# A change to a kernel

A Trainium2 kernel in raw Bass. Each change is traced through the code before it is run; then its result is given, and at the end why.

## The inputs

From the reference program:

~~~python
D_MODEL = 1024
BATCH = 1
SEQ = 512
DEPTH = 2
GRID_W = 64
CTX_LEN = 256
HEAD_DIM = 64
ROPE_BASE = 10000.0
EPS = 1e-6
NEG_INF = -1e30
ATTN_SCALE = HEAD_DIM ** -0.5
Q_BLOCK = 128
CHUNK = 128
A_GROUPS = 4
A_GROUP_DIM = 128
A_WIDTH = A_GROUPS * A_GROUP_DIM
B_HEADS = 4
B_QK_WIDTH = 2 * B_HEADS * HEAD_DIM
B_V_DIM = 2 * HEAD_DIM
B_V_WIDTH = B_HEADS * B_V_DIM
KV_START = 2 * A_WIDTH + B_QK_WIDTH
EVEN_IN = 2 * A_WIDTH + 2 * B_QK_WIDTH + B_V_WIDTH
EVEN_OUT = A_WIDTH + B_V_WIDTH
C_HEADS = 16
C_KV_HEADS = 4
C_GROUP = C_HEADS // C_KV_HEADS
WINDOW = 128
C_Q_WIDTH = C_HEADS * HEAD_DIM
C_KV_WIDTH = C_KV_HEADS * HEAD_DIM
C_IN = C_Q_WIDTH + 2 * C_KV_WIDTH
FFN_HIDDEN = ((8 * D_MODEL + 3 * 256 - 1) // (3 * 256)) * 256
N_EVEN = (DEPTH + 1) // 2
N_ODD = DEPTH // 2
ALPHA = (2 * DEPTH) ** 0.25
BETA = (8 * DEPTH) ** -0.25
LN_EPS = 1e-6
D_FF = ((math.ceil(8 * D_MODEL / 3) + 255) // 256) * 256
RWKV_HEAD = 64
D_A = 3 * D_MODEL // 4
H_A = D_A // RWKV_HEAD
def setup_inputs(seed=0):
    out = dict(first_inputs(seed))
    for name, value in second_inputs(seed + 1).items():
        if name != "x":
            out[name + "_2"] = value
    return out
def setup_inputs(seed=0):
    import zlib
    import numpy as np
    out = dict(_drawn_inputs(seed))
    spreads = {}
    factors = {'norm1_g': 8.0,
     'norm2_g': 6.718,
     'sgu_b': 3.604,
     'diff_lq1': 200.0,
     'diff_lk1': 4.423,
     'diff_lq2': 4.447,
     'diff_subln_g': 8.0,
     'odd_sink': 8.0,
     'final_g': 2.812,
     'ctx_2': 14.806,
     'ada_b_2': 5.44,
     'ev_w2_2': 8.0,
     'ev_a0_2': 8.0,
     'ev_a2_2': 6.339,
     'ev_k_k_2': 170.932,
     'ev_k_a_2': 6.936,
     'ev_r_k_2': 3.054,
     'ev_lnx_g_2': 200.0,
     'ev_lnx_b_2': 200.0,
     'ev_pool_scale_2': 37.187,
     'od_rpb_2': 64.0}
    for name, (base, spread) in spreads.items():
        noise = np.random.default_rng([zlib.crc32(name.encode()), seed]).standard_normal(out[name].shape)
        drawn = base * np.exp(spread * noise) if base else spread * noise
        out[name] = __import__('jax').numpy.asarray(drawn.astype(out[name].dtype))
    for name, factor in factors.items():
        out[name] = (out[name] * factor).astype(out[name].dtype)
    return out
~~~

## The kernel

This version passes the check below. Parts that the changes do not touch are left out, as marked.

~~~python
import math
from contextlib import ExitStack
import concourse.bass as bass
from concourse import mybir
F32 = mybir.dt.float32
F32R = mybir.dt.float32r
ALU = mybir.AluOpType
ACT = mybir.ActivationFunctionType
AX = mybir.AxisListType
P = 128
D = 1024
KC = D // P
LAT, CTX = 512, 256
TOK = LAT + CTX
HEAD = 64
# ... lines 16 to 20 left out
RING = 4
# ... lines 22 to 26 left out
SCALE = HEAD ** -0.5
# ... lines 28 to 46 left out
ROWCOL = {"lam": 0, "sink": 256, "sgu_b": 272}
NROWS = 784
class Stage:
    def __init__(self, k, name):
        self.k, self.name = k, name
    def __enter__(self):
        k = self.k
        self.ids = list(k.sem_pools[k.stage_no % 2])
        self.clear = k.sem_pools[(k.stage_no + 1) % 2] if k.stage_no else None
# ... lines 56 to 61 left out
    def sem(self, name):
        s = self.k.nc.alloc_semaphore(f"{self.name}_{self.k.stage_no}_{name}", num=self.ids.pop(0))
        self.mine.append(s)
        return s
    def sb(self, name, shape, dtype=F32):
        return self.k.tmp.enter_context(self.k.nc.sbuf_tensor(f"{self.name}_{self.k.stage_no}_{name}", shape, dtype))
    def clear_last(self, pool):
        if self.clear:
            pool.drain()
            pool.sem_clear(range(self.clear[0], self.clear[-1] + 1))
# ... lines 72 to 75 left out
class Feed:
    def __init__(self, k, plan, ring, name):
        self.plan, self.at = plan, 0
        self.ring = ring
        self.landed = [k.nc.alloc_semaphore(f"{name}_landed{s}") for s in range(RING)]
# ... lines 81 to 90 left out
        before = self.base[stage][slot] + sum(1 for e in pattern[:j] if e[0] == slot)
        return slot, before, sum(1 for e in pattern if e[0] == slot)
    def issue(self, sp, stage, i, ahead=None, only=None):
        for j, (slot, src, mul, off) in enumerate(self.plan[stage][2]):
# ... lines 95 to 103 left out
            sp.dma_start(self.ring[:, slot, 0:w], t).then_inc(self.landed[slot], 16)
    def program(self, sp, side=None):
        s = self.at
        n = self.plan[s][1]
        self.issue(sp, s, 0, ahead=False)
# ... lines 109 to 119 left out
    def wait(self, pe, i, j):
        slot, before, per = self.count(self.at, j)
        pe.wait_ge(self.landed[slot], 16 * per * i + 16 * (before + 1))
# ... lines 123 to 126 left out
        slot, before, per = self.count(self.at, j)
        eng.wait_ge(self.used[slot], per * i + before + 1)
class Split:
    def __init__(self, k, st, slots, width=KC * P):
# ... lines 131 to 133 left out
        self.products, self.high_ready = st.sem("products"), st.sem("high_ready")
    def start(self, pe):
        pe.sem_inc(self.products, self.slots)
    def entry(self, i, j, base):
        return len(self.k.feed.plan[self.k.feed.at][2]) * i + base + j
    def write_high(self, act, i, j, base=0):
        feed = self.k.feed
        slot, before, per = feed.count(feed.at, j)
        w = feed.plan[feed.at][2][j][1].shape[2]
        act.wait_ge(feed.landed[slot], 16 * per * i + 16 * (before + 1))
        act.wait_ge(self.products, self.entry(i, j, base) + 1)
# ... lines 145 to 147 left out
        slot, before, per = feed.count(feed.at, j)
# ... lines 149 to 153 left out
        feed = self.k.feed
        slot, before, per = feed.count(feed.at, j)
        pe.wait_ge(feed.used[slot], per * i + before + 1)
        return j % self.slots
    def wait_done(self, eng, i, j, base=0):
        eng.wait_ge(self.products, self.entry(i, j, base) + 1 + self.slots)
    def products_of(self, pe, dst, weights, values, first=True, last=True):
        pairs = ((0, 0), (0, 1), (1, 0))
        for n, (a, b) in enumerate(pairs):
            mm = pe.matmul(dst, weights[a], values[b], start=first and n == 0, stop=last and n == 2)
        return mm
class ModulationProducts:
    def __init__(self, k, st, names):
        self.k, self.names = k, names
        self.vec = st.sb("mod_vec", [P, KC, 32])
        self.pick4, self.pick = st.sb("mod_pick4", [P, 4, 2]), st.sb("mod_pick", [P, 2])
        self.zeroed, self.vec_ready = st.sem("mod_zeroed"), st.sem("mod_vec_ready")
        self.pick_landed, self.pick_ready = st.sem("mod_pick_landed"), st.sem("mod_pick_ready")
    def load(self, sp):
        picked = self.k.io["ident"].rearrange("p (q r) -> p q r", q=4)[:, :, 0:2]
        sp.dma_start(self.pick4[:, :, :], picked).then_inc(self.pick_landed, 16)
    def scalar(self, act):
        act.wait_ge(self.zeroed, 1)
        for s, name in enumerate(self.names):
# ... lines 178 to 184 stand in the diff
        dve.drain()
        dve.tensor_tensor(self.pick[:, :], self.pick4[:, 0, :], self.pick4[:, 2, :], ALU.add).then_inc(self.pick_ready, 1)
    def product(self, pe, acc, c, weights):
        q = c % 4
        return pe.matmul(acc[32 * q:32 * q + 32, :], self.vec[:, c, :], weights, start=c < 4, stop=c >= 4)
    def turn(self, pe, bank, at, rows, n):
        return pe.matmul(bank[:, bass.ds(at, 2)], rows[:, n * P:(n + 1) * P], self.pick[:, :], start=True, stop=True)
class SideModulation:
    def __init__(self, k, st, names, groups=6 * D // 512, bank=6, at=0):
        self.k, self.groups = k, groups
        self.products = ModulationProducts(k, st, names)
        self.rows = st.sb("side_rows", [P, 512])
        self.rows_copied, self.turned = st.sem("side_rows_copied"), st.sem("side_turned")
        self.bank, self.acc = k.ps[:, bank, at:at + 8 * groups], k.ps[:, 7, :]
    def accumulate_tiles(self, pe, group, slots):
        side = self.k.side
        if group == 0:
            pe.wait_ge(self.products.vec_ready, 1)
        else:
            pe.wait_ge(self.rows_copied, group)
        for j in slots:
            slot = side.wait(pe, group, j)
            for c in range(KC):
                mm = self.products.product(pe, self.acc[:, j * P:(j + 1) * P], c, side.ring[:, slot, c * P:(c + 1) * P])
            side.done(mm, j)
    def accumulate(self, pe, i, group):
        side = self.k.side
        if isinstance(group, int) and group == 0:
            pe.wait_ge(self.products.vec_ready, 1)
        else:
            pe.wait_ge(self.rows_copied, group)
        for j in range(4):
            slot = side.wait(pe, i, j)
            for b in range(2):
                mm = self.products.product(pe, self.acc, 2 * j + b, side.ring[:, slot, 512 * b:512 * b + 512])
            side.done(mm, j)
    def copy(self, dve, i, group):
# ... lines 222 to 224 left out
        dve.tensor_copy(self.rows[:, :], self.acc).then_inc(self.rows_copied, 1)
    def copy_by_scalar(self, act, group):
# ... lines 227 to 229 left out
        act.activation(self.rows[:, :], self.acc, ACT.Copy).then_inc(self.rows_copied, 1)
    def turn(self, pe, group):
        pe.wait_ge(self.rows_copied, group + 1)
        if isinstance(group, int) and group == 0:
            pe.wait_ge(self.products.pick_ready, 1)
        for n in range(4):
            mm = self.products.turn(pe, self.bank, 8 * group + 2 * n, self.rows, n)
        mm.then_inc(self.turned, 1)
# ... lines 238 to 246 left out
def program(nc, io, out):
    k = K()
    k.nc = nc
    k.io = io
    k.stage_no = 0
    with ExitStack() as ctx:
        def sb(name, shape):
            return ctx.enter_context(nc.sbuf_tensor(name, shape, F32))
# ... lines 255 to 279 left out
        with mixer(k, True, TOK, (4, TOK, 4, 512)):
            with ExitStack() as k.tmp:
                gating_mlp(k)
            project_in(k, "diff_in", DIFF_WORK, 5, TOK, rope=True)
# ... lines 284 to 288 left out
        with mixer(k, True, 0, (8, LAT, 2, 256)):
            project_in(k, "window_in", WINDOW_WORK, 6, LAT, rope=True,
# ... lines 291 to 350 left out
def entry_tiles(work):
    return [tile for kind, tiles, *_ in work for tile in tiles]
# ... lines 353 to 413 left out
def modulation(k, c, cc, bias):
    feed = k.feed
    GROUPS = 4
    with ExitStack() as k.tmp, Stage(k, "modulation") as st:
        products = ModulationProducts(k, st, (c, cc))
        rows = st.sb("rows", [P, 2, 512])
# ... lines 420 to 425 left out
        def _(sp):
            products.load(sp)
# ... lines 428 to 432 left out
        def _(act):
            products.scalar(act)
# ... lines 435 to 439 left out
        def _(pe):
            def turn(g):
                pe.wait_ge(rows_copied, g + 1)
                for n in range(4):
                    mm = products.turn(pe, outs, 8 * g + 2 * n, rows[:, g % 2, :], n)
                mm.then_inc(turned, 1)
            pe.wait_ge(products.vec_ready, 1)
            for g in range(GROUPS):
                if g >= 2:
                    pe.wait_ge(rows_copied, g - 1)
                for j in range(RING):
                    slot = feed.wait(pe, g, j)
                    for c_ in range(KC):
                        mm = products.product(pe, acc[:, g % 2, j * P:(j + 1) * P], c_, k.ring[:, slot, c_ * P:(c_ + 1) * P])
                    feed.done(mm, j)
                if g == 1:
                    pe.wait_ge(products.pick_ready, 1)
                if g > 0:
                    turn(g - 1)
# ... lines 459 to 463 left out
            turn(GROUPS - 1)
        @st.block.vector
        def _(dve):
            products.vector(dve)
            for g in range(GROUPS):
# ... lines 469 to 471 left out
                dve.tensor_copy(rows[:, g % 2, :], acc[:, g % 2, :]).then_inc(rows_copied, 1)
# ... lines 473 to 499 left out
    def __init__(self, k, st, tokens, bank, updated, base, squares=None):
# ... lines 501 to 515 left out
class TokenSums:
# ... lines 517 to 521 left out
    def build(self, act):
        act.activation(self.pick[:, :, :], self.k.ones[:, :].unsqueeze(1).to_broadcast([P, 4, P]), ACT.Copy, scale=0.0)
        act.drain()
        for i in range(4):
            rows = slice(32 * i, 32 * i + 32)
            ins = act.activation(self.pick[rows, i, :], self.k.ones[rows, :], ACT.Copy, scale=1.0 / 32)
# ... lines 528 to 548 left out
class NormedStream:
    def __init__(self, k, st, tokens, scale_at, shift_at, gain, offset=None, kept=False, context=False, by_columns=False,
# ... lines 551 to 571 left out
        if context:
            self.landed = st.sem("norm_context_landed")
    def load(self, sp):
        if self.context:
            sp.dma_start(self.k.h[:, :, LAT:TOK], self.k.io["ctx2"]).then_inc(self.landed, 16)
# ... lines 577 to 583 left out
    def gpsimd(self, pool, only=None):
# ... lines 585 to 669 left out
    def vector(self, dve, weights=None):
        if self.offset is not None:
            self.centre(dve)
            dve.wait_ge(self.summed, KC)
        if self.rooted:
            self.prepare(dve)
        else:
            self.factor(dve, self.prepare)
        if weights:
            weights()
        self.apply(dve)
# ... lines 681 to 708 left out
    def apply(self, dve):
        dve.drain()
        if self.context:
            dve.wait_ge(self.landed, 16)
# ... lines 713 to 741 left out
def early_products(k, pe, norm, split, tiles):
    LAG = 2
    for step in range(KC + LAG * (len(tiles) - 1)):
        for low in range(2):
# ... lines 746 to 749 left out
            for n, (e, dst, tokens) in enumerate(tiles):
# ... lines 751 to 765 left out
                if c == KC - 1 and low:
                    mm.then_inc(split.products, 1)
# ... lines 768 to 816 left out
def tile_products(k, pe, i, j, dst, src, tokens, split=None, chunks=range(KC), first=True, last=True):
# ... lines 818 to 827 left out
    if split:
        mm.then_inc(split.products, 1)
    else:
        k.feed.done(mm, j)
def token_products(k, pe, i, j, dst, src, tokens, split):
# ... lines 833 to 839 left out
    mm.then_inc(split.products, 1)
# ... lines 841 to 847 left out
def project_out(k, tokens, gate_at, squares, restore=False):
    with ExitStack() as k.tmp, Stage(k, "project") as st:
# ... lines 850 to 880 left out
        def _(pe):
# ... lines 882 to 900 left out
            mm.then_inc(split.products, 1)
# ... lines 902 to 928 left out
def feed_forward(k, tokens, gate_at, squares, stream, next_c=None, next_bias=None):
    feed, side = k.feed, k.side
    FIRST, UP, DOWN = 2, 4 * (HALF // 2), 8
    with ExitStack() as k.tmp, Stage(k, "feed") as st:
# ... lines 933 to 941 left out
        if next_c:
            side.ring = st.sb("side_ring", [P, SIDE, KC * P])
            sm = SideModulation(k, st, next_c)
# ... lines 945 to 951 left out
        def _(sp):
            if next_c:
                sm.products.load(sp)
# ... lines 955 to 979 left out
        def _(pe):
            split.start(pe)
            for h in range(2):
                (first, _), (up, _), (down, _) = sections(h)
                def chunk(i, p, n):
# ... lines 985 to 988 left out
                    if next_c and isinstance(i, int):
                        sm.accumulate(pe, 0, 6 * h)
                    elif next_c and p == 0:
                        sm.turn(pe, i + 6 * h)
                    elif next_c:
                        sm.accumulate(pe, i, i + (6 * h + 1))
# ... lines 995 to 998 left out
                else:
                    norm.tensor(pe)
                    early_products(k, pe, norm, split, [(0, GATE, tokens), (1, UPR, tokens)])
                    if next_c:
                        sm.accumulate(pe, 0, 0)
# ... lines 1004 to 1008 left out
                if next_c:
                    sm.turn(pe, 6 * h + 5)
# ... lines 1011 to 1019 left out
                mm.then_inc(split.products, 1)
# ... lines 1021 to 1029 left out
        def _(act):
            act.sem_inc(gated, 1)
            for h in range(2):
# ... lines 1033 to 1044 left out
                else:
# ... lines 1046 to 1049 left out
                    if next_c:
                        sm.products.scalar(act)
# ... lines 1052 to 1071 left out
        def _(dve):
            dve.sem_inc(multiplied, 1)
            dve.sem_inc(y_free, 2)
            for h in range(2):
# ... lines 1076 to 1086 left out
                if h == 0:
                    norm.vector(dve, lambda: split.write_low(dve, 0, 0))
                    if next_c:
                        sm.products.vector(dve)
                chunk(0, 0, 0, e)
                if next_c:
                    sm.copy(dve, 0, 6 * h)
# ... lines 1094 to 1096 left out
                with dve.Fori(0, HALF // 2) as i:
                    for p in range(2):
                        chunk(i, p, 2 * i + (p + 1), e1)
                    if next_c:
                        sm.copy(dve, i, i + (6 * h + 1))
# ... lines 1102 to 1111 left out
            if next_c:
                sm.finish(dve, k.mod_next, next_bias)
# ... lines 1114 to 1121 left out
def project_in(k, name, work, slots, q_tokens, rope=False, more=None, stream=None):
# ... lines 1123 to 1125 left out
    for _, tiles, _ in work:
        entries.append(at)
        at += len(tiles)
    features = [n for n, (kind, *_) in enumerate(work) if kind != "v"]
    ranks = {n: f for f, n in enumerate(features)}
    with ExitStack() as k.tmp, Stage(k, name) as st:
# ... lines 1132 to 1134 left out
        if rope:
            rot, cos, sin = constants(k, st, "rot", "cos", "sin")
            tmp = st.sb("rope_tmp", [P, LAT])
            landed, turned, roped = st.sem("constants_landed"), st.sem("turned"), st.sem("roped")
        def place(n):
            kind, _, i = work[n]
# ... lines 1141 to 1144 left out
        def _(sp):
            if rope:
                for dst, const in ((rot, "rot"), (cos, "cos"), (sin, "sin")):
                    sp.dma_start(dst[:, :], k.io[const]).then_inc(landed, 16)
# ... lines 1149 to 1153 left out
            st.clear_last(pool)
            if norm:
                norm.after_split(pool)
                split.write_low(pool, 0, 1)
                norm.gpsimd(pool)
            for e in range(2 if norm else 1, at):
                split.write_low(pool, 0, e)
        @st.block.tensor
        def _(pe):
            def turn(f):
                if f == 0:
                    pe.wait_ge(landed, 48)
                pe.wait_ge(feature_copied, f + 1)
                if f >= 2:
                    pe.wait_ge(roped, f - 1)
                dst, _, _ = place(features[f])
                pe.matmul(turned_bank(f), rot[:, :], dst[:, 0:LAT], start=True, stop=True).then_inc(turned, 1)
            split.start(pe)
            if norm:
                norm.tensor(pe)
                early_products(k, pe, norm, split, [(entries[n], region(k, n), place(n)[1]) for n in range(2)])
            tokens_done = 0
            for n, (kind, tiles, _) in enumerate(work):
                if kind == "v":
                    for e in range(len(tiles)):
# ... lines 1179 to 1184 stand in the diff
                                                 slice(first, first + len(tiles)), split)
                        if t < T - 1:
                            mm.then_inc(values_done, 1)
                        else:
                            mm.then_inc(split.products, len(tiles))
                        tokens_done += 1
                else:
                    f = ranks[n]
                    dst, tokens, _ = place(n)
                    if f >= 2:
                        pe.wait_ge(feature_copied, f - 1)
                    if not (norm and n < 2):
# ... lines 1197 to 1203 stand in the diff
            def refill(n):
                for e in range(entries[n] + slots, min(entries[n] + len(work[n][1]) + slots, at)):
                    split.write_high(act, 0, e)
            if norm:
                norm.scalar(act)
                for e in range(2):
                    split.write_high(act, 0, e)
                norm.high(act)
            for e in range(2 if norm else 0, min(slots, at)):
                split.write_high(act, 0, e)
            groups = 0
            for n, (kind, tiles, first) in enumerate(work):
                last = entries[n] + len(tiles) - 1
                if kind == "v":
                    if norm and norm.kept and not groups:
                        act.wait_ge(norm.keep_done, 1)
                    for t in range(T):
                        if t < T - 1:
                            act.wait_ge(values_done, groups * (T - 1) + t + 1)
                        else:
                            split.wait_done(act, 0, last)
                        bank = 4 + (groups * T + t) % 2
                        act.activation(k.v[:, t, P * first:P * (first + len(tiles))], k.ps[:, bank, 0:P * len(tiles)],
                                       ACT.Copy).then_inc(values_copied, 1)
# ... lines 1228 to 1238 left out
        def _(dve):
# ... lines 1240 to 1245 left out
            if rope:
                dve.wait_ge(landed, 48)
                for f, n in enumerate(features):
# ... lines 1249 to 1257 left out
class PairAttention:
    def __init__(self, k, st, steps, width, lead):
        self.k, self.steps, self.lead = k, steps, lead
        self.narrow = width <= 512
        self.ident, self.ident_landed = st.sb("ident", [P, P]), st.sem("ident_landed")
# ... lines 1263 to 1269 left out
        self.scores_done, self.max_ready, self.exp_done = st.sem("scores_done"), st.sem("max_ready"), st.sem("exp_done")
        self.recip_ready = st.sem("recip_ready")
        self.probs_ready = st.sem("first_probs_ready"), st.sem("second_probs_ready")
        self.turn_done, self.turned_ready = st.sem("turn_done"), st.sem("turned_ready")
        self.values_done, self.out_read = st.sem("values_done"), st.sem("out_read")
    def load(self, sp):
        sp.dma_start(self.ident[:, :], self.k.io["ident"]).then_inc(self.ident_landed, 16)
    def out(self, pair):
        return self.k.ps[:, 6 + pair % 2, 0:LAT]
    def score_area(self, n, s):
        return self.k.ps[:, 2 * s + n % 2, :] if self.narrow else region(self.k, s)
    def turn_area(self, n, s):
        width = P * len(self.steps[n]["blocks"])
        return self.k.ps[:, 4 + s, 0:width] if self.narrow else region(self.k, 2, width)
    def tensor(self, pe):
        k, steps = self.k, self.steps
        before = 2 if self.narrow else 1
        def scores(n):
            step = steps[n]
            if n >= before:
                pe.wait_ge(self.max_ready, 2 * (n - before) + 2)
            for at, (a, b, key) in enumerate(step["parts"]):
                for s in range(2):
                    rows = slice(64 * s, 64 * s + 64)
                    mm = pe.matmul(self.score_area(n, s)[:, a:b], step["q"][rows, :], key[rows, :], start=True, stop=True)
# ... lines 1295 to 1300 stand in the diff
            elif not self.narrow and (n or s):
                pe.wait_ge(self.turned_ready, 2 * n + s)
            for b, at in enumerate(steps[n]["blocks"]):
                block = self.probs[:, n % 2, s, self.lead + at:self.lead + at + P]
                mm = pe.transpose(self.turn_area(n, s)[:, b * P:(b + 1) * P], block, self.ident[:, :])
            mm.then_inc(self.turn_done, 1)
        def values(n):
            step = steps[n]
            pe.wait_ge(self.turned_ready, 2 * n + 2)
            if step["first"] and step["pair"] >= 2:
                pe.wait_ge(self.out_read, step["pair"] - 1)
            tiles = step["values"]
            for b, (tile, rows) in enumerate(tiles):
                for s in range(2):
# ... lines 1315 to 1321 stand in the diff
                scores(n + 1)
            if 1 <= n <= len(steps):
                turn(n - 1, 0)
            if n >= 2:
                values(n - 2)
            if 1 <= n <= len(steps):
                turn(n - 1, 1)
    def prepare(self, dve, n, s, parts, bound=HUGE):
        dve.wait_ge(self.scores_done, 2 * n + s + 1)
        if n:
            dve.wait_ge(self.exp_done, 2 * n + s - 1)
        for m, (a, b, added) in enumerate(parts):
            last = m == len(parts) - 1
            least = self.negmax[:, n % 2, s:s + 1] if last else self.least[:, n % 2, s:s + 1]
            ins = dve.tensor_tensor_reduce(self.scores[:, s, self.lead + a:self.lead + b], self.score_area(n, s)[:, a:b], added,
                                           -1.0, bound, ALU.add, ALU.min, least)
            if last:
                ins.then_inc(self.max_ready, 1)
            else:
                dve.drain()
                bound = least
    def weigh(self, dve, n):
        for s in range(2):
            dve.wait_ge(self.exp_done, 2 * n + s + 1)
            dve.reciprocal(self.recip[:, n % 2, s:s + 1], self.sums[:, n % 2, s:s + 1]).then_inc(self.recip_ready, 1)
# ... lines 1347 to 1383 left out
def gating_mlp(k):
    nc, feed = k.nc, k.feed
    T, G = TOK // P, 4
    with Stage(k, "gating") as st:
# ... lines 1388 to 1391 left out
        rows = st.sb("rows", [P, NROWS])
# ... lines 1393 to 1395 left out
        landed = st.sem("constants_landed")
# ... lines 1397 to 1402 left out
        def _(sp):
            sp.dma_start(wst[:, :, :], k.io["sgu_wt"]).then_inc(landed, 16)
            sp.dma_start(rows[:, :], k.io["rows"].partition_broadcast(P)).then_inc(landed, 16)
# ... lines 1406 to 1417 left out
        def _(pe):
# ... lines 1419 to 1438 left out
            pe.sem_inc(split.products, 4)
            gates(1)
            gates(2)
            pe.wait_ge(landed, 32)
# ... lines 1443 to 1472 left out
        def _(dve):
# ... lines 1474 to 1483 left out
            dve.reciprocal(rstd[:, :, :], rstd[:, :, :])
            dve.drain()
            for g in range(G):
                for t in range(T):
                    part = v[:, t, g * P:(g + 1) * P]
                    ins = dve.tensor_scalar(part, part, mv[:, t, g, 0:1], rstd[:, t, g:g + 1], ALU.subtract, ALU.mult)
                ins.then_inc(normed, 1)
            dve.wait_ge(landed, 32)
            for g in range(G):
                dve.wait_ge(mixed, g + 1)
                bias = rows[:, ROWCOL["sgu_b"] + g * P:ROWCOL["sgu_b"] + (g + 1) * P]
                mo = k.mo[:, g, :]
                dve.tensor_tensor(mo.rearrange("p (t c) -> p t c", t=T), region(k, MIX_REGION[g]).rearrange("p (t c) -> p t c", t=T),
                                  bias.unsqueeze(1).to_broadcast([P, T, P]), ALU.add)
                dve.drain()
                dve.wait_ge(u_ready, g + 1)
                dve.tensor_tensor(mo, mo, u[:, g, :], ALU.mult).then_inc(done, 1)
    feed.at += 1
def diff_attention(k):
    H, T = 4, TOK // P
    N = H * T
    FIRST = 2 * KC
    with Stage(k, "diff") as st:
        side = k.side
# ... lines 1508 to 1514 stand in the diff
        probs = st.sb("probs", [P, 2, 2, TOK])
        mixed = st.sb("mixed", [P, 2, TOK])
        turned = st.sb("turned", [P, 2, TOK])
        negmax = st.sb("negmax", [P, 2, 2])
        sums, ratio = st.sb("sums", [P, 2, N]), st.sb("ratio", [P, 2, 2])
        o, osq = st.sb("o", [P, N, P]), st.sb("osq", [P, T, P])
        squares, scale = st.sb("squares", [P, N]), st.sb("scale", [P, N])
        dots_ready, lam_exp, lam_ready = st.sem("dots_ready"), st.sem("lam_exp"), st.sem("lam_ready")
        scores_done, max_ready, exp_done = st.sem("scores_done"), st.sem("max_ready"), st.sem("exp_done")
        mixed_ready, turn_done, turned_ready = st.sem("mixed_ready"), st.sem("turn_done"), st.sem("turned_ready")
        values_done, out_read, squared = st.sem("values_done"), st.sem("out_read"), st.sem("squared")
        squares_read, scale_ready, root_ready = st.sem("squares_read"), st.sem("scale_ready"), st.sem("root_ready")
        scaled, head_turned, head_read = st.sem("scaled"), st.sem("head_turned"), st.sem("head_read")
        out_area = k.ps[:, 6, 0:P]
        units = []
        for h in range(H):
            for t in range(T):
                keys = [(0, 512), (512, 768)] if t < LAT // P else [(512, 768)]
# ... lines 1533 to 1539 stand in the diff
                side.issue(sp, side.at, g)
        @st.block.gpsimd
        def _(pool):
            st.clear_last(pool)
            for h in range(H):
                pool.wait_ge(out_read, T * (h + 1))
                if h:
                    pool.wait_ge(squares_read, h)
                part = o[:, T * h:T * (h + 1), :]
                pool.tensor_tensor(osq[:, :, :], part, part, ALU.mult).then_inc(squared, 1)
        @st.block.tensor
        def _(pe):
            def scores(n):
                u = units[n]
                if n > 0:
                    pe.wait_ge(max_ready, 2 * n)
                if n >= 5 and n % 3 == 2:
                    sm.turn(pe, (n - 5) // 3)
                for at, (a, b) in enumerate(u["keys"]):
                    for s in range(2):
                        half = slice(64 * s, 64 * s + 64)
                        mm = pe.matmul(region(k, s)[:, a - u["off"]:b - u["off"]], k.q[half, u["h"], u["t"] * P:(u["t"] + 1) * P],
                                       k.key[half, u["h"], a:b], start=True, stop=True)
                        if at == len(u["keys"]) - 1:
                            mm.then_inc(scores_done, 1)
            def turn(n):
                pe.wait_ge(mixed_ready, n + 1)
                if n:
                    pe.wait_ge(turned_ready, n)
                for b in range(units[n]["n"] // P):
                    cols = slice(b * P, (b + 1) * P)
                    mm = pe.transpose(region(k, 2)[:, cols], mixed[:, n % 2, cols], ident[:, :])
                mm.then_inc(turn_done, 1)
# ... lines 1573 to 1583 left out
            for n in range(N + 2):
                if n + 1 < N:
                    scores(n + 1)
                if n == 1:
                    pe.wait_ge(ident_landed, 16)
                if 1 <= n <= N:
                    turn(n - 1)
                if n >= 2:
                    values(n - 2)
                if n == N + 1:
                    sm.turn(pe, sm.groups - 1)
                if 1 <= n < N and n % 3:
                    sm.accumulate_tiles(pe, n // 3, range(0, 2) if n % 3 == 1 else range(2, SIDE))
# ... lines 1597 to 1604 left out
        def _(act):
# ... lines 1606 to 1618 left out
            sm.products.scalar(act)
            for n in range(N + 1):
# ... lines 1621 to 1625 left out
                if n and n % 3 == 0:
                    sm.copy_by_scalar(act, n // 3 - 1)
# ... lines 1628 to 1635 left out
        def _(dve):
            def maxima(n):
                u = units[n]
                for s in range(2):
                    dve.wait_ge(scores_done, 2 * n + s + 1)
                    if n:
                        dve.wait_ge(exp_done, 2 * n + s - 1)
                    dve.tensor_tensor_reduce(scores_out[:, s, 0:u["n"]], region(k, s, u["n"]), none[:, 0:u["n"]], -1.0, HUGE,
                                             ALU.add, ALU.min, negmax[:, n % 2, s:s + 1]).then_inc(max_ready, 1)
            def weigh(n):
                m = n % 2
                dve.wait_ge(exp_done, 2 * n + 2)
                dve.reciprocal(ratio[:, m, 0:1], sums[:, 1, n:n + 1])
                dve.drain()
                dve.scalar_tensor_tensor(out=ratio[:, m, 1:2], in0=sums[:, 0, n:n + 1], scalar=ratio[:, m, 0:1], in1=lam[:, :],
                                         op0=ALU.mult, op1=ALU.mult)
                dve.drain()
            def mix(n):
                u, m = units[n], n % 2
                if n >= 2:
                    dve.wait_ge(turn_done, n - 1)
                dve.scalar_tensor_tensor(out=mixed[:, m, 0:u["n"]], in0=probs[:, m, 1, 0:u["n"]], scalar=ratio[:, m, 1:2],
                                         in1=probs[:, m, 0, 0:u["n"]], op0=ALU.mult, op1=ALU.add).then_inc(mixed_ready, 1)
            def put_out(n):
                dve.wait_ge(values_done, n + 1)
                dve.tensor_copy(o[:, n, :], out_area).then_inc(out_read, 1)
# ... lines 1662 to 1669 stand in the diff
                dve.tensor_tensor_reduce(junk[:, :], rows[:, 128 * j:128 * j + 64], rows[:, 128 * j + 64:128 * j + 128],
                                         1.0, 0.0, ALU.mult, ALU.add, dots[:, j:j + 1])
                dve.drain()
            dve.tensor_scalar(gain[:, :], col(k, "subln"), 1.0 - LAM_INIT, None, ALU.mult).then_inc(dots_ready, 1)
            for n in range(1, N + 1):
                if n < N:
                    maxima(n)
                if n == 1:
                    dve.wait_ge(lam_exp, 1)
                    dve.scalar_tensor_tensor(out=lam[:, :], in0=dots[:, 1:2], scalar=LAM_INIT, in1=dots[:, 0:1],
                                             op0=ALU.subtract, op1=ALU.subtract)
# ... lines 1681 to 1686 stand in the diff
                    add_squares(n // T - 1)
            put_out(N - 2)
            put_out(N - 1)
            add_squares(H - 1)
            sm.finish(dve, k.mod[:, FIRST:6 * KC, :], col(k, "ada_b", FIRST, 6 * KC - FIRST))
            dve.drain()
            dve.scalar_tensor_tensor(out=scale[:, :], in0=sums[:, 0, :], scalar=EPS, in1=sums[:, 0, :], op0=ALU.mult, op1=ALU.mult)
            dve.drain()
            dve.scalar_tensor_tensor(out=scale[:, :], in0=squares[:, :], scalar=1.0 / P, in1=scale[:, :],
                                     op0=ALU.mult, op1=ALU.add).then_inc(scale_ready, 1)
            dve.wait_ge(root_ready, 1)
            dve.reciprocal(scale[:, :], scale[:, :])
            dve.drain()
            for h in range(H):
                part = o[:, T * h:T * (h + 1), :]
                dve.tensor_tensor(part, part, scale[:, T * h:T * (h + 1)].unsqueeze(2).to_broadcast([P, T, P]),
                                  ALU.mult).then_inc(scaled, 1)
    side.at += 1
# ... lines 1705 to 1711 stand in the diff
            kc = pair // 4
            for t in range(4):
                key = k.key[:, kc, :]
                left = P if t > 0 else 0
                parts = [(0, left + P, key[:, t * P - left:(t + 1) * P]), (left + P, left + P + CTX, key[:, LAT:TOK])]
                tiles = ([t - 1] if left else []) + [t, 4, 5]
                n = left + P + CTX
                if t < 3:
                    parts.append((n, n + P, key[:, (t + 1) * P:(t + 2) * P]))
                    tiles.append(t + 1)
                    n += P
                steps.append(dict(n=n, pair=pair, first=t == 0, cols=slice(t * P, (t + 1) * P), parts=parts,
                                  q=k.q[:, pair, t * P:(t + 1) * P], blocks=range(0, n, P),
                                  values=[(k.v[:, tile, P * kc:P * (kc + 1)], slice(0, P)) for tile in tiles],
                                  mask=mask[:, (0 if left else P):(0 if left else P) + n]))
        att = PairAttention(k, st, steps, 640, 1)
        N = len(steps)
        def sink(pair, s):
            at = 8 * (pair // 4) + 4 * s + pair % 4
# ... lines 1731 to 1738 stand in the diff
            st.clear_last(pool)
            for n in range(N):
                att.gpsimd(pool, n)
        @st.block.tensor
        def _(pe):
            att.tensor(pe)
        @st.block.scalar
        def _(act):
            att.scalar(act)
        @st.block.vector
        def _(dve):
            def prepare(n):
                step = steps[n]
                for s in range(2):
                    bound = sink(step["pair"], s)
                    if step["first"]:
                        if n:
                            dve.wait_ge(att.exp_done, 2 * n + s - 1)
# ... lines 1757 to 1763 stand in the diff
                    prepare(n)
                if n:
                    att.weigh(dve, n - 1)
                if n > 4 and n % 4 == 2:
                    att.put_out(dve, n // 4 - 1)
            att.put_out(dve, 7)
MASK_BLOCKS = ((0, 1), (1, 0), (2, 3))
def load_column_mask(k, sp):
    for kind, g in MASK_BLOCKS:
        a, b = max(16 * g - 8, 0), min(16 * g + 24, GRID_W)
        at = a - (16 * g - 8)
        for half in range(2):
            for r in range(8):
                row, rows = 64 * half + 8 * r, 16 * g + 8 * half
                sp.dma_start(k.column_mask[row:row + 8, kind, at:at + b - a],
                             k.io["column_mask"][rows:rows + 8, a:b]).then_inc(k.mask_sem, 16)
def neighbourhood_attention(k):
    LEFT = {0: [(128, 256), (64, 128)], 1: [(128, 384)], 2: [(256, 512)], 3: [(384, 512), (0, 64)]}
    AT, WIDTH = (256, 0, 0, 448), (192, 256, 256, 192)
    with Stage(k, "neighbour") as st:
        bias, raw_bias = st.sb("bias", [P, 2, 2, 640]), st.sb("raw_bias", [P, 2, 256])
        zeros = st.sb("zeros", [P, CTX])
        bias_landed, bias_ready, raw_free = st.sem("bias_landed"), st.sem("bias_ready"), st.sem("raw_free")
        steps = []
        for pair in range(8):
            for g in range(4):
# ... lines 1790 to 1799 left out
                steps.append(dict(n=at, pair=pair, first=g == 0, cols=slice(g * P, (g + 1) * P), g=g, parts=parts,
                                  q=k.q[:, pair, 64 + g * P:64 + (g + 1) * P], blocks=[at for at, _, _ in blocks],
                                  values=[(tile, rows) for _, tile, rows in blocks]))
# ... lines 1803 to 1882 left out
def lora_and_pooling(k):
    feed = k.feed
    wide_high, wide_low, gate = k.lora
    with Stage(k, "lora") as st:
# ... lines 1887 to 1900 left out
        zeroed, copied, mixed, landed, pooled_ready, products = (st.sem("zeroed"), st.sem("copied"), st.sem("mixed"),
                                                                 st.sem("landed"), st.sem("pooled_ready"), st.sem("pool_products"))
# ... lines 1903 to 1905 left out
        def _(sp):
            norm.load(sp)
            sp.wait_ge(norm.keep_done, 1)
            sp.dma_start(invc[:, :, :], k.io["pool_inv"]).then_inc(landed, 16)
            sp.dma_start(poolw[:, :, :], k.io["pool_w"]).then_inc(landed, 16)
# ... lines 1911 to 1924 left out
        def _(pe):
# ... lines 1926 to 1933 left out
            pe.wait_ge(landed, 32)
# ... lines 1935 to 1941 left out
            mm.then_inc(products, 1)
        @st.block.scalar
        def _(act):
# ... lines 1945 to 1963 left out
            act.wait_ge(products, 1)
# ... lines 1965 to 1967 left out
        def _(dve):
# ... lines 1969 to 1985 left out
            dve.wait_ge(landed, 32)
# ... lines 1987 to 2003 left out
class HeadSums:
    def __init__(self, k, st):
        self.k = k
        self.bones, self.pick = st.sb("bones", [P, P]), st.sb("pick", [P, 4, P])
        self.zeroed, self.landed = st.sem("pick_zeroed"), st.sem("bones_landed")
    def clear(self, pool):
        pool.memset(self.pick[:, :, :], 0.0).then_inc(self.zeroed, 1)
    def load(self, sp):
        sp.dma_start(self.bones[:, :], self.k.io["bones"]).then_inc(self.landed, 16)
        sp.wait_ge(self.zeroed, 1)
        for q in range(4):
            for h in range(2):
                sp.dma_start(self.pick[32 * q + 16 * h:32 * q + 16 * h + 16, q, :],
                             self.k.io["bones"][64 * h:64 * h + 16, :]).then_inc(self.landed, 16)
    def wait(self, eng):
        eng.wait_ge(self.landed, 144)
# ... lines 2020 to 2033 left out
def rwkv_in(k):
# ... lines 2035 to 2037 left out
    with Stage(k, "rwkv_in") as st:
# ... lines 2039 to 2068 left out
        def _(pool):
            st.clear_last(pool)
            sums.clear(pool)
# ... lines 2072 to 2154 left out
def rwkv_pairs(k):
# ... lines 2156 to 2164 left out
    with Stage(k, "rwkv") as st:
# ... lines 2166 to 2190 left out
        sm, sf = st.sb("sm", [P, 2, 2, HEAD]), st.sb("sf", [P, 2, HEAD])
        zs, sa = st.sb("zs", [P, 2, HEAD]), st.sb("sa", [P, 2, HEAD])
        t1, root = st.sb("t1", [P, TOK]), st.sb("root", [P, QT])
        S = {n: st.sem(n) for n in (
            "constants", "own_ready", "wa_landed", "landed", "val_even", "val_odd", "prep_done",
# ... lines 2196 to 2218 left out
        def _(sp):
# ... lines 2220 to 2225 left out
            for j in range(PAIRS):
# ... lines 2227 to 2230 left out
                for dst, m in ((unit, UNIT), (key, KEY), (rec, REC)):
                    sp.dma_start(dst, k.mixed_pairs[j, m]).then_inc(S["landed"], 16)
# ... lines 2233 to 2244 left out
        def _(pool):
            st.clear_last(pool)
            sums.clear(pool)
# ... lines 2248 to 2256 left out
            def rates(j, d):
                pool.wait_ge(S["lin_ready"], 2 * j + d + 1)
                pool.wait_ge(S["landed"], 48 * (j + 1))
# ... lines 2260 to 2315 left out
        def _(pe):
# ... lines 2317 to 2321 left out
            def low_rank(dst, high, low, rows, m):
                return wide(dst, ((high, wide_high[rows, m, :]), (high, wide_low[rows, m, :]), (low, wide_high[rows, m, :])))
# ... lines 2324 to 2471 left out
            def recur(i):
# ... lines 2473 to 2483 left out
                for s in range(NCH):
                    last = s == NCH - 1
                    if i >= 0:
                        state = [sm[:, d, s % 2, :] for d in range(2)]
# ... lines 2488 to 2542 left out
        def _(act):
# ... lines 2544 to 2597 left out
            def root_y(e):
                act.wait_ge(S["var_done"], e + 1)
                act.activation(root[:, :], k.ps[:, 4, 0:QT], ACT.Sqrt, scale=256.0 / HEAD, bias=eps[:, 0:1]).then_inc(S["root_ready"], 1)
# ... lines 2601 to 2686 left out
        def _(dve):
# ... lines 2688 to 2700 left out
            def query(j, d):
                dve.wait_ge(S["exp_ready"], 2 * j + d + 1)
                dve.wait_ge(S["landed"], 48 * (j + 1))
# ... lines 2704 to 2762 left out
            def advance(i):
# ... lines 2764 to 2801 left out
                if inverting:
                    inverse(i, 4, 2)
                    inverse(i, 4, 3)
                    for d in range(2):
                        dve.memset(sm[:, d, 0, :], 0.0).then_inc(S["state_ready"], 1)
# ... lines 2807 to 2829 left out
            def recur(i):
                j = i + 1
                for s in range(NCH):
                    if i >= 0 and s < NCH - 1:
                        f = [factor[:, i % 2, d, ORDER[d][s]:ORDER[d][s] + 1] for d in range(2)]
                        dve.drain()
                        for d in range(2):
                            dve.tensor_scalar(sf[:, d, :], sm[:, d, s % 2, :], f[d], None, ALU.mult)
                        dve.drain()
                        for d in range(2):
                            dve.wait_ge(S["ds_done"], 22 * i + (2 * s + d + 1))
                            dve.scalar_tensor_tensor(out=sm[:, d, (s + 1) % 2, :], in0=k.ps[:, 2 + d, 0:64], scalar=f[d], in1=sf[:, d, :],
# ... lines 2842 to 2863 left out
            dve.tensor_scalar(centre2[:, :], ident2[:, :], -1.0 / HEAD, None, ALU.add).then_inc(S["centre_ready"], 1)
# ... lines 2865 to 2874 left out
def _constants(np):
# ... lines 2876 to 2878 left out
    nf = HEAD // 4
    inv = 10000.0 ** (-np.arange(nf, dtype=np.float32) / nf)
    ang = np.stack([(pos // GRID_W)[:, None] * inv, (pos % GRID_W)[:, None] * inv], axis=1).astype(np.float32)
    ang = np.broadcast_to(ang[:, :, None, :], (LAT, 2, 2, nf)).reshape(LAT, HEAD).T
# ... lines 2883 to 2911 left out
def _layout(np, x):
# ... lines 2913 to 2926 left out
    wq = w[:, :1024].reshape(D, 16, HEAD)[:, order].reshape(D, 1024)
    a["odd_in"] = _tiles(np.concatenate([wq, w[:, 1024:]], 1))
    a["odd_out"] = _tiles(x["odd_w_out"][0].reshape(16, HEAD, D)[order].reshape(1024, D))
# ... lines 2930 to 2945 left out
    a["rows"] = np.concatenate([x[n].reshape(-1) for n in ("diff_lq1", "diff_lk1", "diff_lq2", "diff_lk2", "odd_sink", "sgu_b")])
# ... lines 2947 to 2955 left out
    io = {n: nc.dram_tensor(f"in_{n}", v.shape, F32, kind="ExternalInput").ap() for n, v in arrays.items()}
# ... lines 2957 to 2961 left out
~~~

## The check

Each version is built for the chip and then run in the instruction-level simulator with its race detector on. The run must end, and the outputs must be finite and agree with the reference within bounds. A version can fail by a data race, a semaphore race, a deadlock, NaN or inf, wrong values, a read of memory that it has not written, or a refusal by the build. The simulator fills memory that was never written with NaN and refuses most reads of bytes that still belong to an earlier tile. The race detector takes semaphore waits and drains, with what follows from them, as order. Queue order serves between TensorE's matmuls and transposes, except in the row-tile case below; on another engine it does not order a compute instruction's write after an earlier compute instruction's read, whatever the distance. It also counts as data races, when nothing orders them, two engines on one PSUM bank and 32-partition quadrant, reads included; two matmuls from different row tiles of one tiling mode into one bank and quadrant; and two Pool instructions in which different Q7 cores both read or both write the same 16 partitions, the cores being counted from each operand's start partition. A wait on an engine's compute instruction covers its earlier compute instructions. Most reads of SBUF or PSUM bytes last written under another tensor's name are refused, padding included.

## Change 1, to the kernel above

~~~diff
--- before.py
+++ after.py
@@ -178,7 +178,11 @@
             ins = act.activation(self.vec[:, :, s], col(self.k, name, 0, KC), ACT.Silu)
         ins.then_inc(self.vec_ready, 1)
     def vector(self, dve):
+        self.clear(dve)
+        self.add_picks(dve)
+    def clear(self, dve):
         dve.memset(self.vec[:, :, :], 0.0).then_inc(self.zeroed, 1)
+    def add_picks(self, dve):
         dve.wait_ge(self.pick_landed, 16)
         for q in (0, 2):
             dve.tensor_tensor(self.pick4[:, q, :], self.pick4[:, q, :], self.pick4[:, q + 1, :], ALU.add)
@@ -1179,6 +1183,8 @@
                         split.wait(pe, 0, entries[n] + e)
                     first = entries[n] % slots
                     for t in range(T):
+                        if rope and t == 2 and n == len(work) - 1:
+                            turn(len(features) - 1)
                         if tokens_done >= 2:
                             pe.wait_ge(values_copied, tokens_done - 1)
                         mm = wide_token_products(k, pe, k.ps[:, 4 + tokens_done % 2, 0:P * len(tiles)], k.hn, t,
@@ -1197,7 +1203,7 @@
                         tile_products(k, pe, 0, entries[n], region(k, f % 2, tokens), k.hn, tokens, split)
                     if rope and f > 0:
                         turn(f - 1)
-            if rope:
+            if rope and work[-1][0] != "v":
                 turn(len(features) - 1)
         @st.block.scalar
         def _(act):
@@ -1295,6 +1301,8 @@
                     if at == len(step["parts"]) - 1:
                         mm.then_inc(self.scores_done, 1)
         def turn(n, s):
+            if n == 0 and s == 0:
+                pe.wait_ge(self.ident_landed, 16)
             pe.wait_ge(self.probs_ready[s], n + 1)
             if self.narrow and n:
                 pe.wait_ge(self.turned_ready, 2 * (n - 1) + s + 1)
@@ -1315,7 +1323,6 @@
                     mm = pe.matmul(self.out(step["pair"])[64 * s:64 * s + 64, step["cols"]], tile[rows, 64 * s:64 * s + 64],
                                    self.turned[rows, n % 2, s, b * P:(b + 1) * P], start=b == 0, stop=b == len(tiles) - 1)
             mm.then_inc(self.values_done, 1)
-        pe.wait_ge(self.ident_landed, 16)
         scores(0)
         for n in range(len(steps) + 2):
             if n + 1 < len(steps):
@@ -1508,7 +1515,7 @@
         side.ring = st.sb("side_ring", [P, SIDE, KC * P])
         sm = SideModulation(k, st, ("c", "cc"), (6 * KC - FIRST) // 4, 1, 2 * P)
         ident, ident_landed = st.sb("ident", [P, P]), st.sem("ident_landed")
-        rows, rows_landed = st.sb("rows", [P, NROWS]), st.sem("rows_landed")
+        rows, rows_landed = st.sb("rows", [P, 4 * HEAD]), st.sem("rows_landed")
         dots, lam, gain = st.sb("dots", [P, 2]), st.sb("lam", [P, 1]), st.sb("gain", [P, 1])
         junk = st.sb("junk", [P, HEAD])
         scores_out, none = st.sb("scores", [P, 2, TOK]), st.sb("none", [P, TOK])
@@ -1533,7 +1540,7 @@
                 units.append(dict(h=h, t=t, keys=keys, off=keys[0][0], n=TOK - keys[0][0]))
         @st.block.sync
         def _(sp):
-            sp.dma_start(rows[:, :], k.io["rows"].partition_broadcast(P)).then_inc(rows_landed, 16)
+            sp.dma_start(rows[:, :], k.io["rows"][ROWCOL["lam"]:ROWCOL["lam"] + 4 * HEAD].partition_broadcast(P)).then_inc(rows_landed, 16)
             sp.dma_start(ident[:, :], k.io["ident"]).then_inc(ident_landed, 16)
             sm.products.load(sp)
             for g in range(sm.groups):
@@ -1662,8 +1669,9 @@
             def add_squares(h):
                 dve.wait_ge(squared, h + 1)
                 dve.tensor_reduce(squares[:, T * h:T * (h + 1)], osq[:, :, :], AX.X, ALU.add).then_inc(squares_read, 1)
+            sm.products.clear(dve)
             dve.memset(none[:, :], 0.0)
-            sm.products.vector(dve)
+            dve.drain()
             maxima(0)
             dve.wait_ge(rows_landed, 16)
             for j in range(2):
@@ -1681,6 +1689,8 @@
                     dve.drain()
                 weigh(n - 1)
                 mix(n - 1)
+                if n == 1:
+                    sm.products.add_picks(dve)
                 if n >= 3:
                     put_out(n - 3)
                 if n >= T + 4 and n % T == 4:
@@ -1705,7 +1715,7 @@
 def window_attention(k):
     with Stage(k, "window") as st:
         mask, = constants(k, st, "window_mask")
-        rows, sinks = st.sb("rows", [P, NROWS]), st.sb("sinks", [P, 16])
+        rows, sinks = st.sb("rows", [P, 16]), st.sb("sinks", [P, 16])
         landed = st.sem("constants_landed")
         steps = []
         for pair in range(8):
@@ -1731,8 +1741,8 @@
             return sinks[:, at:at + 1]
         @st.block.sync
         def _(sp):
+            sp.dma_start(rows[:, :], k.io["rows"][ROWCOL["sink"]:ROWCOL["sink"] + 16].partition_broadcast(P)).then_inc(landed, 16)
             sp.dma_start(mask[:, :], k.io["window_mask"]).then_inc(landed, 16)
-            sp.dma_start(rows[:, :], k.io["rows"].partition_broadcast(P)).then_inc(landed, 16)
             att.load(sp)
         @st.block.gpsimd
         def _(pool):
@@ -1757,7 +1767,7 @@
                         dve.tensor_copy(att.scores[:, s, 0:1], bound)
                     att.prepare(dve, n, s, [(0, step["n"], step["mask"])], bound)
             dve.wait_ge(landed, 32)
-            dve.tensor_scalar(sinks[:, :], rows[:, ROWCOL["sink"]:ROWCOL["sink"] + 16], -1.0, None, ALU.mult)
+            dve.tensor_scalar(sinks[:, :], rows[:, :], -1.0, None, ALU.mult)
             dve.drain()
             for n in range(N + 1):
                 if n < N:
~~~

### Trace

1. Hunks in order.
- `ModulationProducts.vector` becomes `clear` (memset `vec`, inc `zeroed`) plus `add_picks` (`pick4`, `pick`, inc `pick_ready`).
- `project_in`, tensor: the last `turn` moves inside the last "v" group at `t == 2`. It touches `turned_bank(f)`, `feature_copied`, `roped`, `turned`.
- The trailing `turn` is kept only when `work[-1][0] != "v"`.
- `PairAttention.tensor`: `pe.wait_ge(self.ident_landed, 16)` moves into `turn(0, 0)`.
- `diff_attention`: `rows` shrinks from [P, 784] to [P, 256], with a sliced DMA.
- `diff_attention`, vector: `clear`, memset `none`, `drain`, `maxima(0)`; `add_picks` moves to n == 1 after `mix(0)`.
- `window_attention`: `rows` becomes [P, 16] with a sliced DMA issued before the mask's; the `tensor_scalar` reads `rows[:, :]`.

2. The split method. `vector` calls `clear` then `add_picks`, so `modulation` and `feed_forward` issue the same instructions as before. `SideModulation.products` is a `ModulationProducts`, so both names exist there. In `add_picks` the in-place adds for q = 0 and 2 follow `wait_ge(self.pick_landed, 16)`, and `dve.drain()` stands before the add that reads `pick4[:, 0, :]` and `pick4[:, 2, :]`. Nothing internal changed.

3. `project_in`: is the last feature turned exactly once? With "v" last, each feature f > 0 still issues `turn(f - 1)`, leaving `turn(len(features) - 1)`. The new line fires for n == len(work)-1 and t == 2. T itself is defined in lines left out. The window steps read `k.v[:, tile, ...]` for tiles 4 and 5, which the value loop over t has to write, so t reaches 5. With a last entry other than "v", the old trailing call remains. The count of `turned` is unchanged in either case, as is its order f = 0, 1, ..., last.

4. Can the early `turn` deadlock? Let L be the last feature. It waits for `feature_copied` L+1 and `roped` L-1. Scalar walks `work` in order, so the copy of L precedes any wait for this last group's values. The products of L were issued by TensorE before this group. Scalar's refill waits in `write_high` are for entry e-slots, and for `refill(n)` e stops at `entries[n] + len(work[n][1]) + slots`, so they name products no later than work n. `roped` L-1 means that features 0 to L-2 are roped, whose turns stand earlier on the queue. At t = 2 the v group has issued t = 0 and 1, and Scalar can reach their copies without the turn. The position of Scalar's feature copy among its refills is left out, but neither side of it needs a later TensorE instruction of this group. No cycle follows.

5. Does the turn hit a bank in use by the values? Values use `4 + tokens_done % 2`, banks 4 and 5. `turned_bank` is in omitted lines. Could it be 4 or 5? In the version before, `turn(f - 1)` came right after the last feature's products and the v group's first product then started with no wait on `roped`, while Vector reads the turned bank. A shared bank would have raced there; that version passes, so the banks are separate. `region(k, f % 2, tokens)` is no longer written by TensorE after the last feature. Reuse of the turned bank itself is held by `if f >= 2: pe.wait_ge(roped, f - 1)`.

6. Does the inserted matmul break an accumulation? It stands between two calls of `wide_token_products`, after t = 1's `then_inc(values_done, 1)` and before t = 2's first product. It has `start=True, stop=True` in another bank; the Trainium skill says `first_mm` clears bits only in its own bank and quadrants. No group is open across it in the printed code. The matmul increments only `turned`, so `values_done` and `split.products` counts hold. It reads `dst` after Scalar's copy, and Vector's rope of L waits for its completion as before. The values products read `k.hn` and the split slots, neither rewritten by rope.

7. `PairAttention`: who reads `ident` before the new wait? The printed reader is `pe.transpose(..., self.ident[:, :])` in `turn`. `scores(0)` and `scores(1)` read `step["q"]` and `key`. In the loop, n = 0 issues `scores(1)` only; n = 1 issues `scores(2)` and then `turn(0, 0)`, which waits 16. `turn(0, 1)` and all later ones follow on the same queue behind that wait. One DMA contributes 16, so the wait means that it has fully landed. Both the narrow and wide users enter by this path. Could Scalar or Vector have relied on the earlier wait? Their first reads hang on `scores_done`, and their operands do not include `ident`.

8. `diff` rows. j = 0 reads columns 0:64 and 64:128; j = 1 reads 128:192 and 192:256. The slice is `ROWCOL["lam"]` = 0 to 4*64 = 256, exactly the four lambda vectors at the head of `a["rows"]`. All 256 columns are written under `rows`, 16 on `rows_landed`, and Vector waits 16. The source is one-dimensional with 784 elements, so its slice broadcasts as the whole did. The space falls by 2112 bytes per partition.

9. `diff` Vector start. Previously the drain in `vector` separated `memset(none)` from `maxima(0)`. The new `dve.drain()` directly after the memset does that job. `none` is then only read. `zeroed` is incremented by the memset of `vec` itself, so Scalar's SiLU writes at `act.wait_ge(self.zeroed, 1)` are ordered after it. TensorE's `accumulate_tiles` at n = 1 waits `vec_ready`, independent of picks.

10. Is `pick_ready` too late for anyone? TensorE needs it in `sm.turn(pe, 0)`, reached in `scores(5)`, called at loop n = 4. Vector reaches `add_picks` in its n = 1 trip: `maxima(1)` waits `scores_done` 3 and 4 and `exp_done` 1 and 2; `lam_exp` 1; `weigh(0)` waits `exp_done` 2; `mix(0)`. Scores 1 need `max_ready` 2, from `maxima(0)`. None needs TensorE's first side turn. `pick_landed` comes from `sm.products.load(sp)`, before the side issue loop on SP, so it cannot wait on side progress. A middle turn (n = 8) and the final one, group 7, rely on the same earlier wait.

11. Do neighbours of the moved block suffer? Before it, `mix(0)` writes `mixed[:, 0]`; after it comes `maxima(2)`. `pick4` and `pick` are separate buffers. The moved drain only adds order there. Between `maxima(0)` and the dots loop no drain was removed. Each dot has its own `dve.drain()`, so `lam` arithmetic and `gain` are unchanged. `weigh(1)` writes `ratio[:, 1]` while `mix(0)` read `ratio[:, 0]`; `weigh(2)` writes index 0 after the drains in `weigh(1)`.

12. Window. `rows` 256:272 of the source lands in columns 0:16. The new `tensor_scalar` has [P, 16] in and out, and `sink` indexes at most 8+4+3 = 15. Two DMAs increment `landed` by 16 each. Does the swapped order matter? The printed consumer waits for 32, both full, so neither order nor partial counts matter. Sixteen fp32 values per partition are 64 bytes, a slow but legal DMA. `NROWS` still serves `gating_mlp`.

13. Weighing. No step leads to a failure. The riskiest new access is the early `turn` in the value group, closed by `pe.wait_ge(feature_copied, f + 1)` and `pe.wait_ge(roped, f - 1)`, with bank separation following from step 5. The delayed `add_picks` closes at TensorE's `pick_ready` wait. What remains uncertain is in omitted lines of `project_in`. The forecast is a pass.

Verdict before the run: it passes the check (chance of passing: 92 in 100).

### Result

The version passed the check. It also gave the right result on a Trainium2 chip.

## Why change 1 passed

A near version failed with a data race:

~~~text
RaceCondition: Single-core race (core 0)
READ(diff_5_none) without proper synchronization with prior op WRITE(diff_5_none) which is DVE instruction #154, but this READ is only synchronized with DVE instructions through #152.
Prior Instruction I-3009 : DVE Memset out=[dt.float32@diff_5_none_set:[[768, 128], [1, 768]]] mode=Const constant=0 
[cut]
~~~

From that version to this one:

~~~diff
--- before.py
+++ after.py
@@ -1672,4 +1672,5 @@
             sm.products.clear(dve)
             dve.memset(none[:, :], 0.0)
+            dve.drain()
             maxima(0)
             dve.wait_ge(rows_landed, 16)
~~~

One place where this change could break was the start of the Vector block in `diff_attention`. `dve.memset(none[:, :], 0.0)` writes all 768 columns, and `maxima(0)` reads `none[:, 0:u["n"]]` as an operand of its `tensor_tensor_reduce`. The passing kernel before the change had the drain inside `sm.products.vector(dve)` between the two. The change moves that drain away with `add_picks`, to the trip n == 1, and puts `dve.drain()` directly after the memset.

The near version lacks only that line. Its message names the write to `diff_5_none` as DVE Memset #154 and says that the read is synchronized only through #152. The reader is cut off; it is likely the first reduce of `maxima(0)`. Its `dve.wait_ge(scores_done, 2 * n + s + 1)` waits for TensorE products, which do not depend on the memset of `none`, so that wait does not order the pair.

The deciding rule comes from the check: waits and drains count as order. The message applies it to a write and a later read on one engine. The Trainium skill's VectorE page agrees that a same-engine read after write is not safe by queue order. The near version on a chip is not run.

The picks stay in time: `pick_ready` is first needed in `scores(5)`, while Vector issues `add_picks` at n == 1.

The trace in hindsight. The forecast was right. Step 9 decided it: it named the old drain inside `vector`, the pair memset of `none` and `maxima(0)`, and the new `dve.drain()`. Step 13 ranked the early `turn` as riskiest and left this pair out, though the near run failed here. Steps 3 and 5 rested on left-out lines: T in `project_in`, and `turned_bank`, whose separation from banks 4 and 5 was inferred from the earlier pass. Step 7's claim that Scalar and Vector do not read `ident` also rests partly on left-out lines. The result settles that the simulator finds no race or deadlock at these places; it does not show the left-out lines.

To carry over. When a helper call on VectorE is moved or split, list the drains inside it and check each write and later read on that engine that they separated, such as a memset before the call and a reduce after it.
